# A change to a kernel

A Trainium2 kernel in raw Bass. Each change is traced through the code before it is run; then its result is given, and at the end why.

## The inputs

From the reference program:

~~~python
D_MODEL = 1024
BATCH = 1
SEQ = 2048
DEPTH = 1
HEAD_DIM = 64
A_HEADS = 8
B_HEADS = 8
B_KV_HEADS = 2
IDX_HEADS = 4
IDX_DIM = 64
TOPK_MAX = 256
WINDOW = 128
BLOCK = 128
N_BUCKETS = 32
MAX_DISTANCE = 128
D_FF = 3072
CONV_W = 3
LN_EPS = 1e-5
ALPHA = (2 * DEPTH) ** 0.25
BETA = (8 * DEPTH) ** -0.25
A_Q = A_HEADS * HEAD_DIM
A_KV = HEAD_DIM
IDX_Q = IDX_HEADS * IDX_DIM
IDX_K = IDX_DIM
IDX_W = IDX_HEADS
B_Q = B_HEADS * HEAD_DIM
B_KV = B_KV_HEADS * HEAD_DIM
GATE = 2 * D_MODEL
IN_SIZES = (A_Q, A_KV, A_KV, IDX_Q, IDX_K, IDX_W, B_Q, B_KV, B_KV, GATE)
IN_VALUE_SLOTS = (2, 8)
D_IN = sum(IN_SIZES)
SPLIT_POINTS = tuple(int(c) for c in np.cumsum(IN_SIZES)[:-1])
kernel_name = "hybrid_dsa_swa_sink_gated_deepnorm"
_drawn_inputs = setup_inputs
def setup_inputs(seed: int = 0) -> dict:
    key = jax.random.key(seed)
    ks = jax.random.split(key, 16)
    f32 = jnp.float32
    nrm = lambda k, shape, s: jax.random.normal(k, shape, f32) * s
    col_scale = jnp.concatenate([
        jnp.full((n,), BETA if idx in IN_VALUE_SLOTS else 1.0, f32)
        for idx, n in enumerate(IN_SIZES)])
    return {
        "x": nrm(ks[0], (BATCH, SEQ, D_MODEL), 1.0),
        "w_in": nrm(ks[1], (DEPTH, D_MODEL, D_IN), D_MODEL ** -0.5) * col_scale,
        "w_pa": nrm(ks[2], (DEPTH, A_Q, D_MODEL), A_Q ** -0.5 * BETA),
        "w_pb": nrm(ks[3], (DEPTH, B_Q, D_MODEL), B_Q ** -0.5 * BETA),
        "w_o": nrm(ks[4], (DEPTH, D_MODEL, D_MODEL), D_MODEL ** -0.5 * BETA),
        "attn_sinks": nrm(ks[5], (DEPTH, B_HEADS), 0.5),
        "rel_bias": nrm(ks[6], (N_BUCKETS, A_HEADS + B_HEADS), 0.5),
        "ln1_g": 1.0 + nrm(ks[7], (DEPTH, D_MODEL), 0.02),
        "ln1_b": nrm(ks[8], (DEPTH, D_MODEL), 0.02),
        "w_up": nrm(ks[9], (DEPTH, D_MODEL, 2 * D_FF), D_MODEL ** -0.5 * BETA),
        "conv_w": nrm(ks[10], (DEPTH, CONV_W, 2 * D_FF), CONV_W ** -0.5),
        "conv_b": nrm(ks[11], (DEPTH, 2 * D_FF), 0.02),
        "w_down": nrm(ks[12], (DEPTH, D_FF, D_MODEL), D_FF ** -0.5 * BETA),
        "ln2_g": 1.0 + nrm(ks[13], (DEPTH, D_MODEL), 0.02),
        "ln2_b": nrm(ks[14], (DEPTH, D_MODEL), 0.02),
    }
def setup_inputs(seed=0):
    import zlib
    import numpy as np
    out = dict(_drawn_inputs(seed))
    spreads = {}
    factors = {'w_pa': 4.281,
     'w_pb': 3.557,
     'w_o': 2.741,
     'attn_sinks': 29.528,
     'rel_bias': 7.048,
     'ln1_g': 7.754,
     'ln1_b': 8.184,
     'conv_b': 8.0,
     'ln2_g': 7.512,
     'ln2_b': 7.876}
    for name, (base, spread) in spreads.items():
        noise = np.random.default_rng([zlib.crc32(name.encode()), seed]).standard_normal(out[name].shape)
        drawn = base * np.exp(spread * noise) if base else spread * noise
        out[name] = __import__('jax').numpy.asarray(drawn.astype(out[name].dtype))
    for name, factor in factors.items():
        out[name] = (out[name] * factor).astype(out[name].dtype)
    return out
~~~

## The kernel

This version passes the check below. Parts that the changes do not touch are left out, as marked.

~~~python
from contextlib import ExitStack
import concourse.bass as bass
from concourse import mybir
ALU = mybir.AluOpType
ACT = mybir.ActivationFunctionType
AX = mybir.AxisListType
F32 = mybir.dt.float32
F32R = mybir.dt.float32r
BF16 = mybir.dt.bfloat16
I32 = mybir.dt.int32
P = 128
SEQ, DM, DH = 2048, 1024, 64
NB = SEQ // P
KT = DM // P
HEADS = 8
# ... lines 16 to 18 left out
DFF = 3072
FT = DFF // P
# ... lines 21 to 27 left out
CH = 512
NCH = SEQ // CH
BAND = 384
class Stage:
# ... lines 32 to 36 left out
    def __exit__(self, *a):
        done = self.ctx.__exit__(*a)
# ... lines 39 to 41 left out
    def sb(self, name, shape, dt):
        return self.ctx.enter_context(self.nc.sbuf_tensor(f"{self.name}_{name}", shape, dt))
    def ps(self, name, shape, dt=F32):
        return self.ctx.enter_context(self.nc.psum_tensor(f"{self.name}_{name}", shape, dt))
# ... lines 46 to 50 left out
def f32(ap):
    return ap.bitcast(F32)
# ... lines 53 to 56 left out
def stage_front(nc, xt, w_idx, w_main, rel, onehot, zt, mask, bands, ident, sca, khh, near, nearq, kva):
    with Stage(nc, "frt") as s:
# ... lines 59 to 61 left out
        M, NA = len(blocks), 5
# ... lines 63 to 69 left out
        def first(name, shape, dt):
            return early.enter_context(nc.sbuf_tensor(f"frt_{name}", shape, dt))
        xr = first("xr", [P, 2, KT, CH], F32)
# ... lines 73 to 106 left out
        S = {n: s.sem(n) for n in names}
# ... lines 108 to 123 left out
        plan = [("x", 0, 0), ("iw", 0, 0), ("x", 0, 1), ("iw", 1, 0), ("x", 1, 0), ("x", 1, 1)]
# ... lines 125 to 287 left out
        def _(act):
            counts = 0
            for op, j, k in plan:
# ... lines 291 to 322 left out
                elif op == "evict":
                    act.wait_ge(S["mm"], j + 1)
                    if j >= RO:
                        act.wait_ge(S[f"st{j % RO}"], 16 * (j // RO))
# ... lines 327 to 336 left out
        def _(dve):
# ... lines 338 to 343 left out
            def low_x(i, h):
                a, kk = i % 2, slice(4 * h, 4 * h + 4)
                dve.wait_ge(S["xhd"], 2 * i + h + 1)
                dve.tensor_tensor(xl[:, a, kk, :], xr[:, a, kk, :], f32(xh[:, a, kk, :]), ALU.subtract).then_inc(S["xld"], 1)
            def low_columns(c, t):
                dve.wait_ge(S["iev"], 3 * c + t + 1)
                if t < 2:
                    even, odd = qst[:, c % 2, 2 * t, :], qst[:, c % 2, 2 * t + 1, :]
                    dve.tensor_tensor(even[DH:P], acc[0:DH, t, :], f32(even[0:DH]), ALU.subtract)
                    dve.tensor_tensor(odd[DH:P], acc[DH:P, t, :], f32(odd[DH:P]), ALU.subtract).then_inc(S["iq"], 1)
                else:
                    cs = slice(c * CH, (c + 1) * CH)
                    dve.wait_ge(S["kz"], 1)
                    dve.tensor_tensor(klo[0:DH, cs], acc[0:DH, t, :], f32(khh[0:DH, cs]), ALU.subtract).then_inc(S["iq"], 1)
            def accumulate(g):
# ... lines 359 to 365 left out
                dve.tensor_scalar(o, rl[:, 0, 0:w], wi[:, n, 0:1], None, ALU.mult).then_inc(S["dd"], 1)
                for h in range(1, IDX_HEADS):
                    dve.wait_ge(S["rd"], IDX_HEADS * g + h + 1)
                    dve.wait_ge(S["dd"], IDX_HEADS * g + h)
                    dve.scalar_tensor_tensor(o, rl[:, h, 0:w], wi[:, n, h:h + 1], o, ALU.mult, ALU.add).then_inc(S["dd"], 1)
# ... lines 371 to 373 left out
            def begin():
# ... lines 375 to 384 left out
                dve.wait_ge(S["dv"], link(dve.tensor_scalar(neg1[:], neg[:], 1.0, None, ALU.mult)))
# ... lines 386 to 390 left out
            def turn(t):
# ... lines 392 to 402 left out
                dve.wait_ge(S["dv"], link(dve.tensor_tensor(dif[:], cnt[:], lim[:], ALU.subtract)))
                dve.wait_ge(S["dv"], link(dve.tensor_tensor(dif[:], dif[:], side[:], ALU.mult)))
# ... lines 405 to 419 left out
            def keep(i):
# ... lines 421 to 426 left out
                dve.wait_ge(S["dv"], link(dve.scalar_tensor_tensor(sel[:, 0:w], rank[:, 0:w], need[:, i:i + 1], eq[:, 0:w], ALU.is_le, ALU.mult)))
                dve.wait_ge(S["dv"], link(dve.tensor_tensor(sel[:, 0:w], sel[:, 0:w], gt[:, 0:w], ALU.add)))
                dve.tensor_scalar(src.bitcast(BF16)[:, 0:w], sel[:, 0:w], -1.0, -NEG, ALU.add, ALU.mult).then_inc(S["mkd"], 1)
# ... lines 430 to 434 left out
            for op, j, k in plan:
                if op == "x" and j < 4:
                    low_x(j, k)
                elif op == "iw":
                    kk = slice(4 * j, 4 * j + 4)
                    dve.wait_ge(S["iwh"], j + 1)
                    dve.tensor_tensor(il[:, kk, :], ir[:, kk, :], f32(ih[:, kk, :]), ALU.subtract).then_inc(S["iwl"], 1)
# ... lines 442 to 446 left out
                elif op == "wt":
                    dve.wait_ge(S["tr"], j + 1)
                    dve.tensor_scalar(wi[:, 4 * j:4 * j + 4, :], acc[:, 3, 0:4 * IDX_HEADS].rearrange("p (n h) -> p n h", n=4),
                                      IDX_HEADS ** -0.5 * DH ** -0.5, None, ALU.mult).then_inc(S["wiv"], 1)
# ... lines 451 to 524 left out
ORDER = "0 w 1 w 2 w 3 w 4 w 5 w 6 w 7 w 8 w 9 w 10 w 11 w 12 w 13 14 w 15 w w"
def stage_rest(nc, zt, mask, sinks, yt, ident, near, nearq, kva, pf, plo, phi, own, y, den, M,
               x_in, w_pa, w_pb, w_o, ln1_g, ln1_b, x1, w_up, conv_w, conv_b, w_down, ln2_g, ln2_b, out):
    with Stage(nc, "rs") as s:
        NQ, PS, LAG = 4, 4, 3
        local = iter(range(NB))
        seq = [(1, next(local)) if o == "w" else (0, int(o)) for o in ORDER.split()]
        index = {b: i for i, b in enumerate(seq)}
        pairs = [2 if kind else n + 1 for kind, n in seq]
        first = [sum(pairs[:b]) for b in range(len(seq) + 1)]
# ... lines 535 to 544 left out
        names = ("lsn", "rnd", "kr", "kdone", "tp", "tpe", "vdone", "bhd", "bl0", "bl1", "c0", "c1", "c2", "cmd", "cst",
                 "lq0", "lq1", "lm0", "lm1", "lm2", "lb0", "lb1", "qr", "qd", "kh", "kd", "vt", "vh", "vd", "sqd", "sqr", "dvl",
                 "mmd", "nm", "q2d", "std", "ex", "ph", "pl", "pv", "eva", "evd", "rc", "yd", "st0", "st1")
        S = {n: s.sem(f"a_{n}") for n in names}
        NQ, TQ, TB, R = 4, CH, 4, 3
        NU = NQ * KT
        NH, TH = 4, CH
        NS = FT
# ... lines 553 to 557 left out
        woh, wor, wol, mh, mf, ml, xr, gb1, yh, yr, yl = (M[n] for n in ("woh", "wor", "wol", "mh", "mf", "ml", "xr", "gb1", "yh", "yr", "yl"))
        ph, pr, pl, sg = ([M[f"{n}{i}"] for i in range(R)] for n in ("ph", "pr", "pl", "sg"))
        acc, ur, uh, ul = ([M[f"{n}{i}"] for i in range(2)] for n in ("acc", "ur", "uh", "ul"))
        xh, xl, hh, hl, dr, dh, dl, c = (M[n] for n in ("xh", "xl", "hh", "hl", "dr", "dh", "dl", "c"))
        gb2, cw, cb, halo = (M[n] for n in ("gb2", "cw", "cb", "halo"))
        names = ("wr", "ws", "yld0", "yld1", "yr", "ys", "pr", "ps", "sgd", "ab", "md", "mr", "mu", "mo", "rd1", "dvl", "gb1",
                 "mhd", "ms1", "pw1", "od1", "gd",
                 "tr", "xhd", "xld", "cl", "gb2", "ul0", "ul1", "uhd", "uld", "dl0", "dl1", "dhd", "dsd", "um", "cs", "cv",
                 "ge", "hm", "hr", "hs", "dm", "da", "ms2", "pw2", "od2", "so0", "so1")
        T = {n: s.sem(n) for n in names}
        wl = [s.sem(f"wl{m}") for m in range(KT)]
        pld, gl = ([s.sem(f"{n}{i}") for i in range(R)] for n in ("pld", "gl"))
# ... lines 570 to 576 stand in the diff
        for q in range(NH):
            for t in range(NS):
                ffn_plan.append(("up", q, t))
# ... lines 580 to 586 left out
        widest = index[0, NB - 1]
        last_block = len(seq) - 1
        done_by = max(index[kind, n] for kind in range(2) for n in range(TQ // P))
        def tops_of(b):
            kind, n = seq[b]
            if kind:
                return [(h, 0) for h in range(0, HEADS, 2)]
            return [(h, c) for h in range(HEADS) for c in range(-(-(n + 1) * P // CH))]
        plan, later, pend = [], [], []
        for b, (kind, n) in enumerate(seq):
            pend.append([("q", b, 0)] + ([("kv", b, 0), ("vt", b, 0)] if kind else [])
# ... lines 598 to 600 left out
        def is_ready(op, b):
            n = seq[b][1]
            if op == "q":
                return b == len(asked) and (not asked or tick > asked[b - 1])
            if op == "kv":
                return n < 2 or nv >= first[index[1, n - 2] + 1]
# ... lines 607 to 613 left out
        while nv < len(steps):
            room, left = [], 2.2
            cur = steps[nl][0] if nl < len(steps) else len(seq)
            for b in range(min(len(seq), cur + NQ)):
                while pend[b] and left > 0.3 and is_ready(pend[b][0][0], b):
                    op, _, x = pend[b].pop(0)
                    if op == "q" or op == "kv":
                        asked[b] = tick
                        plan.append((op, b, x))
# ... lines 623 to 631 left out
                    else:
                        left -= 0.2 + (0.5 if seq[b][0] else min(CH, (seq[b][1] + 1) * P - x[1] * CH) / 1024.0)
            can = nl < len(steps) and not pend[steps[nl][0]] and spread_at[steps[nl][0]] + 1 < tick
            if can:
                plan.append(("logits", *steps[nl]))
                nl += 1
            plan += room[:1]
            if nv < (nl - LAG if can else nl):
                b, i = steps[nv]
                plan.append(("values", b, (i, 0)))
                plan += room[1:2]
                plan.append(("values", b, (i, 1)))
# ... lines 644 to 657 stand in the diff
            later = later[2:]
            tick += 1
        plan += later
        users, where = [], {}
        for op, b, x in plan:
# ... lines 663 to 667 left out
        top_end = [1 + max(top_no[("top", b, x)] for x in tops_of(b)) for b in range(len(seq))]
        q_order = [b for op, b, x in plan if op == "q"]
        assert q_order == list(range(len(seq)))
        @block.sync
        def _(sp):
            def load_queries(b):
                kind, n = seq[b]
                c0 = C_QB if kind else C_QA
# ... lines 676 to 681 left out
                if not kind and n >= 2:
                    if n >= 5:
                        sp.wait_ge(S["std"], first[index[0, n - 3] + 1])
# ... lines 685 to 695 left out
            def load_unit(u):
# ... lines 697 to 703 left out
                for a in range(2):
                    r0 = C_G + a * DM + m * P
                    sp.dma_start(sg[u % R][:, a, :], zt[r0:r0 + P, q * TQ:(q + 1) * TQ]).then_inc(gl[u % R], 16)
            def load_y(q):
                if q:
                    sp.wait_ge(T["ab"], KT * q)
                for a in range(2):
                    sp.dma_start(yr[:, a], yt[a, :, q * TQ:(q + 1) * TQ].rearrange("(k p) t -> p k t", p=P)).then_inc(T[f"yld{a}"], 16)
            def load_res(v):
                sp.dma_start(xr[:, v % TB, :], x_in[v * P:(v + 1) * P, :]).then_inc(x0[v % TB], 16)
            def load_out(m):
                sp.dma_start(wor[:, :, m * P:(m + 1) * P], w_o[:, m * P:(m + 1) * P].rearrange("(k p) f -> p k f", p=P)).then_inc(wl[m], 16)
            def store_mid(q, t):
                v = TB * q + t
                sp.wait_ge(T["od1"], v + 1)
                sp.dma_start(x1[v * P:(v + 1) * P, :], xr[:, t, :]).then_inc(st[t], 16)
# ... lines 720 to 725 left out
            def load_up(k):
                sp.dma_start(ur[k % 2][:], w_up[k % NS]).then_inc(T[f"ul{k % 2}"], 16)
            def load_down(p):
# ... lines 729 to 734 stand in the diff
                    sp.wait_ge(S[f"st{i}"], 16 * sum(1 for b in range(done_by + 1) if b % 2 == i))
                load_y(0)
                load_unit(0)
                sp.wait_ge(S["std"], first[-1])
# ... lines 739 to 741 left out
            sp.dma_start(snk[:], sinks.rearrange("(o h) -> o h", o=1).broadcast_to([P, HEADS])).then_inc(S["lsn"], 16)
# ... lines 743 to 746 left out
            for op, b, x in plan:
                if op == "q" and b + 2 < len(seq):
                    load_queries(b + 2)
                elif op == "vt" and seq[b][1] + 2 < NB:
                    load_near(seq[b][1] + 2)
# ... lines 752 to 765 stand in the diff
                    if q and m == 0:
                        store_mid(q - 1, 0)
                        store_mid(q - 1, 1)
                    if u + R < NU:
# ... lines 770 to 773 left out
                    if q and 2 <= m < 2 + TB:
                        sp.wait_ge(st[m - 2], 16 * q)
                        load_res(TB * q + m - 2)
# ... lines 777 to 787 stand in the diff
            load_up(0)
            sp.wait_ge(T["md"], NU)
            for j in range(3):
                sp.dma_start(cw[:, j], conv_w[j].rearrange("(a t p) -> p a t", p=P, a=2), allow_slow_non_contiguous=True).then_inc(T["cl"], 16)
            sp.dma_start(cb[:], conv_b.rearrange("(a t p) -> p a t", p=P, a=2), allow_slow_non_contiguous=True).then_inc(T["cl"], 16)
            load_up(1)
            store_mid(NQ - 1, 0)
            store_mid(NQ - 1, 1)
            sp.wait_ge(T["uld"], 1)
            load_up(2)
            sp.wait_ge(T["mo"], NB)
# ... lines 799 to 802 left out
            store_mid(NQ - 1, 2)
            store_mid(NQ - 1, 3)
            for t in range(TB):
                sp.wait_ge(st[t], 16 * NQ)
            for i, v in enumerate((ln2_g, ln2_b)):
                sp.dma_start(gb2[:, i, :], v.broadcast_to([P, DM])).then_inc(T["gb2"], 16)
# ... lines 809 to 834 left out
        def _(pool):
# ... lines 836 to 848 left out
            pool.tensor_tensor(blo[:, 0], near[:, 0], f32(bhi[:, 0]), ALU.subtract).then_inc(S["bl0"], 1)
# ... lines 850 to 860 left out
            pool.memset(cms[:, 0:1], 0.0).then_inc(S["c2"], 1)
            pool.wait_ge(S["c2"], 10)
            pool.memset(f32(klb[DH:P, 0:5]), 0.0).then_inc(S["c2"], 1)
# ... lines 864 to 884 stand in the diff
                pool.tensor_tensor(rstd2[:, t:t + 1], mv2[:, t, 1:2], mhalf[:], ALU.pow).then_inc(T["pw2"], 1)
        @block.scalar
        def _(act):
            def round_near(kind):
                if kind:
                    act.wait_ge(S["rnd"], 3)
                act.activation(bhi[:, kind], near[:, kind], ACT.Copy).then_inc(S["bhd"], 1)
            for half in range(2):
                act.activation(khh[half * DH:(half + 1) * DH], kva[0:DH], ACT.Copy).then_inc(S["kr"], 1)
            def queries(b):
                act.wait_ge(S[f"lq{b % 2}"], 32 * (b // 2 + 1))
                if b >= NQ:
                    act.wait_ge(S["std"], first[b - NQ + 1])
                act.activation(qst[:, b % NQ, :], kr[:, b % 2, :], ACT.Copy, scale=SCALE).then_inc(S["qr"], 1)
                act.activation(q2[:, b % NQ, :], kr[:, b % 2, :], ACT.Copy, scale=SCALE).then_inc(S["qr"], 1)
            def window_keys(n):
                act.wait_ge(S[f"lb{n % 2}"], 96 * (n // 2 + 1))
                if n >= 2:
                    act.wait_ge(S["std"], first[index[1, n - 2] + 1])
                act.activation(khb[:, n % 2], kbr[:, n % 2, 0], ACT.Copy)
                act.activation(khb[:, 2 + n % 3], kbr[:, n % 2, 1], ACT.Copy).then_inc(S["kh"], 1)
            def window_values(n):
                act.wait_ge(S["vt"], n + 1)
                if n >= 2:
                    act.wait_ge(S["pv"], first[index[1, n - 2] + 1])
# ... lines 910 to 912 left out
            def exponential(k):
# ... lines 914 to 919 left out
                if k >= PS:
                    act.wait_ge(S["pv"], k - PS + 1)
# ... lines 922 to 924 left out
            def evict(b):
                act.wait_ge(S["pv"], first[b + 1])
                if b >= 2:
                    act.wait_ge(S[f"st{b % 2}"], 16 * (b // 2))
# ... lines 929 to 933 left out
                last.then_inc(S["eva"], 1)
# ... lines 935 to 939 left out
            def weights(u):
                act.wait_ge(pld[u % R], 32 * (u // R + 1))
                act.activation(ph[u % R][:], pr[u % R][:], ACT.Copy).then_inc(T["pr"], 1)
                act.wait_ge(gl[u % R], 32 * (u // R + 1))
                act.activation(sg[u % R][:], sg[u % R][:], ACT.Sigmoid).then_inc(T["sgd"], 1)
            def inputs(q):
                if q:
                    act.wait_ge(T["ab"], KT * q)
                else:
                    act.wait_ge(S["pv"], first[widest + 1])
                for a in range(2):
                    act.wait_ge(T[f"yld{a}"], 16 * (q + 1))
                    act.activation(yh[:, a], yr[:, a], ACT.Copy).then_inc(T["yr"], 1)
            for op, b, x in plan:
# ... lines 954 to 960 left out
                elif op == "kv":
                    window_keys(seq[b][1])
                elif op == "vt":
                    window_values(seq[b][1])
# ... lines 965 to 978 stand in the diff
                    for o in out_at[m] if q == 0 else ():
                        act.wait_ge(wl[o], 16)
                        act.activation(woh[:, :, o * P:(o + 1) * P], wor[:, :, o * P:(o + 1) * P], ACT.Copy).then_inc(T["wr"], 1)
# ... lines 982 to 985 left out
                if q + 1 < NQ:
                    inputs(q + 1)
            def round_up(k):
                act.wait_ge(T[f"ul{k % 2}"], 16 * (k // 2 + 1))
# ... lines 990 to 995 stand in the diff
            def round_x(q, g):
                b, half = g // 2, g % 2
# ... lines 998 to 1000 left out
            def centre(k, a):
# ... lines 1002 to 1004 left out
                act.activation(c[:, k % 2, a, :], up(k, a), ACT.Identity, scale=cw[:, 2, a, k % NS:k % NS + 1],
                               bias=cb[:, a, k % NS:k % NS + 1]).then_inc(T["cs"], 1)
            def gate(k):
# ... lines 1008 to 1012 left out
                act.activation(hh[:, k % RH, :], c[:, k % 2, 0, :], ACT.Copy).then_inc(T["hr"], 1)
# ... lines 1014 to 1016 left out
            act.wait_ge(T["mo"], NB)
# ... lines 1018 to 1034 left out
        def _(dve):
# ... lines 1036 to 1041 left out
            def low_values():
                for t in range(4):
                    dve.wait_ge(S["tpe"], t + 1)
                    src = banks[:, t * CH:(t + 1) * CH].rearrange("p (n c) -> p n c", n=4)
                    dve.tensor_tensor(vlo[:, 4 * t:4 * t + 4, 0:DH], src[:, :, DH:P], f32(vhi[:, 4 * t:4 * t + 4, 0:DH]),
                                      ALU.subtract).then_inc(S["vdone"], 1)
            dve.tensor_copy(bq[:, 0], nearq[:, 0]).then_inc(S["rnd"], 1)
            dve.tensor_copy(idb[:], ident[:]).then_inc(S["cst"], 1)
            dve.tensor_scalar(own[0:HEADS].rearrange("p (h q) -> p h q", h=HEADS),
                              ident[0:HEADS, 0:HEADS].rearrange("p (h o) -> p h o", o=1).broadcast_to([HEADS, HEADS, P]),
                              -1.0, None, ALU.mult).then_inc(S["cst"], 1)
            dve.tensor_copy(bq[:, 1], nearq[:, 1]).then_inc(S["rnd"], 1)
            dve.wait_ge(S["cst"], 2)
            def prepare():
                dve.wait_ge(S["lsn"], 16)
                dve.tensor_copy(near[0:1, 1, 1, :].rearrange("p (h q) -> p h q", h=HEADS),
                                snk[0:1].rearrange("p (h o) -> p h o", o=1).broadcast_to([1, HEADS, P])).then_inc(S["rnd"], 1)
                dve.wait_ge(S["kr"], 1)
                dve.tensor_tensor(klo[0:DH], kva[0:DH], f32(khh[0:DH]), ALU.subtract).then_inc(S["kdone"], 1)
                low_values()
                dve.tensor_copy(idr[:], ident[:]).then_inc(S["cst"], 1)
                dve.tensor_copy(irep[:].rearrange("p (a b) -> p a b", a=4),
                                ident[:].rearrange("p (a b) -> p a b", a=1).broadcast_to([P, 4, P])).then_inc(S["cst"], 1)
                dve.wait_ge(S["bhd"], 2)
                dve.tensor_tensor(blo[:, 1], near[:, 1], f32(bhi[:, 1]), ALU.subtract).then_inc(S["bl1"], 1)
            def top(b, x):
                kind, n = seq[b]
# ... lines 1069 to 1088 left out
            def negmax(b):
                kind, n = seq[b]
                dve.wait_ge(S["sqr"], top_end[b])
                if kind:
# ... lines 1093 to 1095 left out
            def spread(b):
                dve.wait_ge(S["nm"], b + 1)
                src = sq[0:HEADS, where[("spread", b, 0)] % 2, 0:P]
                dve.tensor_tensor(q2[DH:DH + HEADS, b % NQ, :].rearrange("p (h q) -> p h q", h=HEADS),
                                  src.rearrange("p (o q) -> p o q", o=1).broadcast_to([HEADS, HEADS, P]),
                                  own[0:HEADS].rearrange("p (h q) -> p h q", h=HEADS), ALU.mult).then_inc(S["q2d"], 1)
            def evict(b):
                dve.wait_ge(S["pv"], first[b + 1])
                if b >= 2:
                    dve.wait_ge(S[f"st{b % 2}"], 16 * (b // 2))
                oe = ov[:, CH:QW].rearrange("p (a e q) -> p a e q", a=2, e=2)
                for e in range(2):
                    rows = slice(e * DH, (e + 1) * DH)
# ... lines 1109 to 1114 stand in the diff
                ties += 1
                ins.then_inc(T["dvl"], 1)
                dve.wait_ge(T["dvl"], ties)
# ... lines 1118 to 1127 stand in the diff
                dve.wait_ge(T["sgd"], u + 1)
                b = 4 * (q % 2) + 2 * (u % 2)
                for a in range(2):
                    dve.tensor_tensor(sg[u % R][:, a, :], ps[:, b + a, :], sg[u % R][:, a, :], ALU.mult).then_inc(T["gd"], 1)
# ... lines 1132 to 1135 left out
            def low_mix(u):
                m = u % KT
                dve.wait_ge(T["mr"], u + 1)
                dve.tensor_tensor(ml[:, m, :], mf[:, m, :], f32(mh[:, m, :]), ALU.subtract).then_inc(T["mu"], 1)
            def spread_of(o, stat, mv, b, done):
# ... lines 1141 to 1144 left out
                dve.tensor_scalar(mv[:, b, 1:2], mv[:, b, 1:2], EPS, None, ALU.add).then_inc(T[done], 1)
            def moments1(q, t):
                v, o = TB * q + t, xr[:, t, :]
# ... lines 1148 to 1150 left out
                dve.scalar_tensor_tensor(o, o, ALPHA, ps[:, b:b + 2, :].rearrange("p a b -> p (a b)"), ALU.mult, ALU.add).then_inc(T["rd1"], 1)
                dve.wait_ge(T["rd1"], v + 1)
                spread_of(o, stat1, mv1, t, "ms1")
            def norm1(q, t):
                v, o = TB * q + t, xr[:, t, :]
                dve.wait_ge(T["pw1"], v + 1)
                tie(dve.scalar_tensor_tensor(o, o, mv1[:, t, 0:1], gb1[:, 0, :], ALU.subtract, ALU.mult))
                dve.scalar_tensor_tensor(o, o, rstd1[:, t:t + 1], gb1[:, 1, :], ALU.mult, ALU.add).then_inc(T["od1"], 1)
            def low_up(k):
# ... lines 1160 to 1162 left out
                dve.tensor_tensor(ul[k % 2][:], ur[k % 2][:], f32(uh[k % 2][:]), ALU.subtract).then_inc(T["uld"], 1)
            def low_down(p):
                dve.wait_ge(T["dhd"], p + 1)
                dve.tensor_tensor(dl[:, p % 2], dr[:, p % 2], f32(dh[:, p % 2]), ALU.subtract).then_inc(T["dsd"], 1)
            def low_x(q, g):
# ... lines 1168 to 1170 left out
                dve.tensor_tensor(xl[:, dst, b * P:(b + 1) * P], ps[:, g % 4, :].rearrange("p (j f) -> p j f", j=4),
                                  f32(xh[:, dst, b * P:(b + 1) * P]), ALU.subtract).then_inc(T["xld"], 1)
            def conv(k, a):
# ... lines 1174 to 1184 left out
                dve.scalar_tensor_tensor(o[:, 2:TH], src[:, 0:TH - 2], w0, o[:, 2:TH], ALU.mult, ALU.add).then_inc(T["cv"], 1)
            def value(k):
# ... lines 1187 to 1189 left out
                dve.tensor_tensor(g, g, c[:, k % 2, 1, :], ALU.mult).then_inc(T["hm"], 1)
                dve.wait_ge(T["hr"], k + 1)
                dve.tensor_tensor(hl[:, k % RH, :], g, f32(hh[:, k % RH, :]), ALU.subtract).then_inc(T["hs"], 1)
            def add_down(q, g, ch, blocks):
                p = 2 * (q * NG + g) + ch
                for b in blocks:
                    o = acc[q % 2][:, b, ch * CH:(ch + 1) * CH]
                    dve.wait_ge(T["dm"], TB * p + b + 1)
                    if g == 0:
                        dve.scalar_tensor_tensor(o, o, ALPHA, ps[:, 4 + b, :], ALU.mult, ALU.add).then_inc(T["da"], 1)
# ... lines 1200 to 1204 left out
            def norm2(q, b):
# ... lines 1206 to 1208 left out
                dve.scalar_tensor_tensor(o, o, rstd2[:, b:b + 1], gb2[:, 1, :], ALU.mult, ALU.add).then_inc(T["od2"], 1)
# ... lines 1210 to 1216 left out
            for op, b, x in plan:
                kind, n = seq[b]
                if op == "q":
                    dve.wait_ge(S["qr"], 2 * (b + 1))
                    dve.scalar_tensor_tensor(qst[DH:P, b % NQ, :], kr[DH:P, b % 2, :], SCALE, f32(qst[DH:P, b % NQ, :]),
                                             ALU.mult, ALU.subtract).then_inc(S["qd"], 1)
                elif op == "kv":
                    dve.wait_ge(S["kh"], n + 1)
                    dve.tensor_tensor(klb[0:DH, n % 2], kbr[0:DH, n % 2, 0], f32(khb[0:DH, n % 2]), ALU.subtract)
                    dve.tensor_tensor(klb[0:DH, 2 + n % 3], kbr[0:DH, n % 2, 1], f32(khb[0:DH, 2 + n % 3]), ALU.subtract).then_inc(S["kd"], 1)
                elif op == "vt":
                    src = sq[:, where[(op, b, x)] % 2, 0:2 * P].rearrange("p (v g d) -> p v g d", v=2, g=2)
                    dve.wait_ge(S["vh"], n + 1)
                    dve.tensor_tensor(vlb[:, n % 2, :, 0:DH], src[:, 0], f32(vhb[:, n % 2, :, 0:DH]), ALU.subtract)
                    dve.tensor_tensor(vlb[:, 2 + n % 3, :, 0:DH], src[:, 1], f32(vhb[:, 2 + n % 3, :, 0:DH]), ALU.subtract).then_inc(S["vd"], 1)
# ... lines 1232 to 1234 left out
                    negmax(b)
                    if b == 0:
                        prepare()
# ... lines 1238 to 1255 stand in the diff
                    u = KT * q + m
                    if (m > 1 or (m == 1 and q == 0)) and u + 1 < NU:
                        weights(u + 1)
                    for o in out_at[m] if q == 0 else ():
                        dve.wait_ge(T["wr"], o + 1)
                        dve.tensor_tensor(wol[:, :, o * P:(o + 1) * P], wor[:, :, o * P:(o + 1) * P], f32(woh[:, :, o * P:(o + 1) * P]),
# ... lines 1262 to 1272 stand in the diff
                norm1(q, 1)
                if q + 1 < NQ:
                    weights(KT * (q + 1) + 1)
# ... lines 1276 to 1281 left out
                if q + 1 < NQ:
                    weights(KT * (q + 1) + 2)
# ... lines 1284 to 1292 left out
            for op, q, x in ffn_plan:
                if op == "turn":
                    low_x(q, x)
                elif op == "up":
# ... lines 1297 to 1306 left out
                    if q and x < TB:
                        if q == 1 and x == 0:
                            dve.wait_ge(T["gb2"], 32)
# ... lines 1310 to 1314 left out
            for b in range(TB):
# ... lines 1316 to 1319 left out
                dve.scalar_tensor_tensor(o, o, rstd2[:, b:b + 1], gb2[:, 1, :], ALU.mult, ALU.add).then_inc(T["od2"], 1)
        @block.tensor
        def _(pe):
# ... lines 1323 to 1330 left out
            def bank(u):
                r = where[u]
                if r >= 2:
# ... lines 1334 to 1338 left out
                    else:
                        pe.wait_ge(S["vd"], seq[b][1] + 1)
                return r % 2
            def top(b, x):
                kind, n = seq[b]
# ... lines 1344 to 1366 left out
            def operands(b, i):
                kind, n = seq[b]
# ... lines 1369 to 1373 left out
            def logits(b, i):
                kind, n = seq[b]
# ... lines 1376 to 1411 left out
            def values(b, i, g):
                k = first[b] + i
                kind, n = seq[b]
# ... lines 1415 to 1421 left out
                if i == 0 and b:
                    if g == 0:
                        pe.wait_ge(S["eva"], b)
                    else:
                        pe.wait_ge(S["evd"], b)
# ... lines 1427 to 1432 left out
                if g:
                    last.then_inc(S["pv"], 1)
# ... lines 1435 to 1465 left out
            def products(u):
# ... lines 1467 to 1473 left out
                for a in range(2):
                    pe.wait_ge(T["ys"], 2 * q + a + 1)
# ... lines 1476 to 1505 left out
            def fall(q, g, ch, blocks):
# ... lines 1507 to 1510 left out
                if p == 0:
                    pe.wait_ge(T["rd1"], NB)
# ... lines 1513 to 1551 left out
            pe.wait_ge(S["ex"], first[-1])
            for q in range(NQ):
                for m in range(KT):
                    products(KT * q + m)
                if q == 0:
                    pe.wait_ge(S["eva"], len(seq))
                    pe.wait_ge(S["evd"], len(seq))
# ... lines 1559 to 1583 left out
def build(nc, x, xt, w_idx, w_main, w_pa, w_pb, w_o, attn_sinks, rel_bias, ln1_g, ln1_b, w_up, conv_w, conv_b, w_down, ln2_g, ln2_b,
# ... lines 1585 to 1588 left out
    yt = nc.dram_tensor("yt", (2, HEADS * DH, SEQ), F32).ap()
    x1 = nc.dram_tensor("x1", (SEQ, DM), F32).ap()
    turns = ExitStack()
    def alias(*specs):
        held = [turns.enter_context(nc.sbuf_tensor(name, shape, dt)) for name, shape, dt in specs]
        turns.close()
        return held
    with nc.sbuf_tensor("ident", [P, P], F32) as ident:
# ... lines 1597 to 1604 left out
        def place(name, kb, shape, dt):
            if kb:
                turns.enter_context(nc.sbuf_tensor(f"before_{name}", [P, int(256 * kb)], F32))
            M[name] = turns.enter_context(nc.sbuf_tensor(f"m_{name}", shape, dt))
            turns.close()
        M = {}
        for name, kb, shape, dt in [
# ... lines 1612 to 1615 left out
                ("bq", 147.5, [P, 2, HEADS, 2 * P], BF16), ("cm", 155.5, [P, 2 * P], BF16), ("cms", 156, [P, P], BF16),
                ("idb", 156.25, [P, P], BF16), ("idr", 156.5, [P, P], F32R), ("irep", 157.5, [P, CH], BF16),
                ("junk", 159, [P, 2, CH], BF16), ("mx", 161, [P, 2, HEADS, NCH], F32),
# ... lines 1619 to 1627 stand in the diff
                ("sg0", 201.75, [P, 2, CH], F32), ("sg1", 152, [P, 2, CH], F32), ("sg2", 156, [P, 2, CH], F32),
                ("stat1", 160, [P, 4, 2, 6], F32), ("stat2", 160.25, [P, 4, 2, 6], F32), ("mv1", 160.5, [P, 4, 2], F32),
                ("mv2", 160.75, [P, 4, 2], F32), ("rstd1", 161, [P, 4], F32), ("rstd2", 161.25, [P, 4], F32), ("mhalf", 161.5, [P, 1], F32),
                ("yr", 161.75, [P, 2, 4, CH], F32), ("yl", 161.75, [P, 2, 4, CH], F32R), ("yh", 177.75, [P, 2, 4, CH], F32R),
# ... lines 1632 to 1640 stand in the diff
        sca, = alias(("sca", [P, area], F32))
        near, nearq = alias(("near", [P, 2, 2, QW], F32), ("nearq", [P, 2, HEADS, 2 * P], F32))
        pf, = alias(("pf", [P, 4, QW], F32))
        plo, phi, own = alias(("plo", [P, 4, QW], F32R), ("phi", [P, 4, QW], F32R), ("own", [P, QW], F32))
        with nc.sbuf_tensor("area", [P, area], F32):
            khh, = alias(("khh", [P, SEQ], F32R))
            kva, = alias(("kva", [P, SEQ], F32))
            y, den = alias(("y", [P, 2, 4, P], F32), ("den", [P, 2, 4, P], F32))
            with nc.sbuf_tensor("strip", [P, SEQ], F32):
                stage_front(nc, xt, w_idx, w_main, rel_bias, onehot, zt, mask, bands, ident, sca, khh, near, nearq, kva)
                stage_rest(nc, zt, mask, attn_sinks[0], yt, ident, near, nearq, kva, pf, plo, phi, own, y, den, M,
                           x[0], w_pa[0], w_pb[0], w_o[0], ln1_g, ln1_b, x1, w_up[0], conv_w[0], conv_b[0], w_down[0], ln2_g, ln2_b, out[0])
# ... lines 1653 to 1700 left out
~~~

## The check

Each version is built for the chip and then run in the instruction-level simulator with its race detector on. The run must end, and the outputs must be finite and agree with the reference within bounds. A version can fail by a data race, a semaphore race, a deadlock, NaN or inf, wrong values, a read of memory that it has not written, or a refusal by the build. The simulator fills memory that was never written with NaN and refuses most reads of bytes that still belong to an earlier tile.

## Change 1, to the kernel above

~~~diff
--- before.py
+++ after.py
@@ -570,7 +570,8 @@
         x0, st = ([s.sem(f"{n}{i}") for i in range(TB)] for n in ("x0", "st"))
         ax = [[s.sem(f"ax{i}{b}") for b in range(TB)] for i in range(2)]
         NF = TB * (NP - 2)
-        out_at = [(), (), (0,), (1,), (2,), (3,), (4, 5), (6, 7)]
+        out_at = [(), (), (0,), (1, 2), (3,), (4, 5), (6,), (7,)]
+        invert_at = {0: (0, 1), 1: (2, 3), KT + 2: (4,), KT + 3: (5,), KT + 4: (6,), KT + 5: (7,)}
         def up(k, a):
             return ps[:, 2 * (k % 2) + a, :]
         ffn_plan = []
@@ -644,14 +645,15 @@
                 plan += room[2:]
                 nv += 1
                 if i == pairs[b] - 1:
+                    done = [("invert", b, a) for a in range(4)] + [("scale", b, 0)]
+                    if b == len(seq) - 1:
+                        plan += held
                     plan.append(("finish", b, 0))
-                    done = [("invert", b, a) for a in range(4)] + [("scale", b, 0)]
-                    if b == len(seq) - 2:
-                        held = done
-                    elif b == len(seq) - 1:
-                        later += held + done
-                    else:
+                    if b < len(seq) - 3:
                         later += done
+                    elif b == len(seq) - 3:
+                        later += done[:2]
+                        held = done[2:]
             else:
                 plan += room[1:]
             plan += later[:2]
@@ -729,6 +731,10 @@
                 g, ch = p // 2 % NG, p % 2
                 sp.dma_start(dr[:, ch], w_down[g * G * P:(g + 1) * G * P, ch * CH:(ch + 1) * CH]
                              .rearrange("(i p) d -> p i d", p=P)).then_inc(T[f"dl{ch}"], 16)
+            def store_y(b):
+                kind, n = seq[b]
+                sp.wait_ge(S["yd"], b + 1)
+                sp.dma_start(yt[kind, :, n * P:(n + 1) * P].rearrange("(a p) q -> p a q", p=P), y[:, b % 2]).then_inc(S[f"st{b % 2}"], 16)
             def begin_tail():
                 sp.wait_ge(S["std"], first[widest + 1])
                 for i in (0, 1):
@@ -752,14 +758,9 @@
                 elif op == "values" and b == widest and x == (NB - 1, 1):
                     begin_tail()
                 elif op == "scale":
-                    kind, n = seq[b]
-                    sp.wait_ge(S["yd"], b + 1)
-                    sp.dma_start(yt[kind, :, n * P:(n + 1) * P].rearrange("(a p) q -> p a q", p=P), y[:, b % 2]).then_inc(S[f"st{b % 2}"], 16)
-            sp.wait_ge(S["st0"], 16 * NB)
-            sp.wait_ge(S["st1"], 16 * NB)
+                    store_y(b)
+            sp.wait_ge(S["pv"], first[-1])
             load_out(0)
-            for m in range(1, 4):
-                load_out(m)
             for q in range(NQ):
                 for m in range(KT):
                     u = KT * q + m
@@ -777,11 +778,19 @@
                         if q == 2:
                             load_rows(0, m - 2)
                     if q == 0:
-                        if m < 4:
-                            load_out(m + 4)
-                            load_res(m)
-                        elif m < 6:
-                            sp.dma_start(gb1[:, m - 4, :], (ln1_g, ln1_b)[m - 4].broadcast_to([P, DM])).then_inc(T["gb1"], 16)
+                        for o in ((1,), (2, 3), (4,), (5,), (6,), (7,))[m] if m < 6 else ():
+                            load_out(o)
+                        if m == 2:
+                            store_y(last_block - 1)
+                        if m >= 4:
+                            load_res(m - 4)
+                        if m >= 6:
+                            sp.dma_start(gb1[:, m - 6, :], (ln1_g, ln1_b)[m - 6].broadcast_to([P, DM])).then_inc(T["gb1"], 16)
+                    elif q == 1 and m == 6:
+                        store_y(last_block)
+                if q + 2 == NQ:
+                    for i in (0, 1):
+                        sp.wait_ge(S[f"st{i}"], 16 * NB)
                 if q + 1 < NQ:
                     load_y(q + 1)
             sp.wait_ge(T["ab"], NU)
@@ -864,21 +873,26 @@
             pool.wait_ge(S["c2"], 11)
             pool.memset(f32(klb[DH:DH + HEADS]), 1.0).then_inc(S["c2"], 1)
             pool.wait_ge(S["c2"], 12)
+            def scale(b):
+                pool.wait_ge(S["eva"], b + 1)
+                pool.wait_ge(S["evd"], b + 1)
+                pool.wait_ge(S["rc"], 4 * (b + 1))
+                pool.tensor_tensor(y[:, b % 2], y[:, b % 2], den[:, b % 2], ALU.mult).then_inc(S["yd"], 1)
             for op, b, x in plan:
                 if op == "logits":
                     k = first[b] + x
                     pool.wait_ge(S["ph"], k + 1)
                     pool.tensor_tensor(plo[:, k % PS, :], pf[:, k % PS, :], f32(phi[:, k % PS, :]), ALU.subtract).then_inc(S["pl"], 1)
                 elif op == "scale":
-                    pool.wait_ge(S["eva"], b + 1)
-                    pool.wait_ge(S["evd"], b + 1)
-                    pool.wait_ge(S["rc"], 4 * (b + 1))
-                    pool.tensor_tensor(y[:, b % 2], y[:, b % 2], den[:, b % 2], ALU.mult).then_inc(S["yd"], 1)
+                    scale(b)
+            scale(last_block - 1)
             pool.wait_ge(T["mhd"], 1)
             for v in range(NB):
                 t = v % TB
                 pool.wait_ge(T["ms1"], v + 1)
                 pool.tensor_tensor(rstd1[:, t:t + 1], mv1[:, t, 1:2], mhalf[:], ALU.pow).then_inc(T["pw1"], 1)
+                if v == TB - 1:
+                    scale(last_block)
             for v in range(NB):
                 t = v % TB
                 pool.wait_ge(T["ms2"], v + 1)
@@ -965,14 +979,17 @@
                 elif op == "logits":
                     exponential(first[b] + x)
                 elif op == "finish":
+                    if b == last_block:
+                        weights(1)
                     evict(b)
-                    if b == last_block - 1:
+                    if b == last_block - 2:
                         inputs(0)
+                    elif b == last_block - 1:
                         weights(0)
             for q in range(NQ):
                 for m in range(KT):
                     u = KT * q + m
-                    if u + 1 < NU and (m != 1 or q == 0):
+                    if u and u + 1 < NU and (m != 1 or q == 0):
                         weights(u + 1)
                     if q and m == 0:
                         weights(u + 2)
@@ -990,6 +1007,9 @@
                 act.activation(uh[k % 2][:], ur[k % 2][:], ACT.Copy).then_inc(T["uhd"], 1)
             def round_down(p):
                 act.wait_ge(T[f"dl{p % 2}"], 16 * (p // 2 + 1))
+                if p == 0:
+                    for t in range(TB):
+                        act.wait_ge(st[t], 16 * NQ)
                 if p >= 2:
                     act.wait_ge(T["dm"], TB * (p - 1))
                 act.activation(dh[:, p % 2], dr[:, p % 2], ACT.Copy).then_inc(T["dhd"], 1)
@@ -1109,6 +1129,12 @@
                     dve.tensor_copy(den[rows, b % 2, 2:4], oe[DH:P, :, e, :])
                     last = dve.tensor_copy(y[rows, b % 2, 2:4], oe[0:DH, :, e, :])
                 last.then_inc(S["evd"], 1)
+            def invert(b, x):
+                if x < 2:
+                    dve.wait_ge(S["eva"], b + 1)
+                else:
+                    dve.wait_ge(S["evd"], b + 1)
+                dve.reciprocal(den[:, b % 2, x], den[:, b % 2, x]).then_inc(S["rc"], 1)
             ties = 0
             def tie(ins):
                 nonlocal ties
@@ -1118,10 +1144,9 @@
             def weights(u):
                 dve.wait_ge(T["pr"], u + 1)
                 dve.tensor_tensor(pl[u % R][:], pr[u % R][:], f32(ph[u % R][:]), ALU.subtract).then_inc(T["ps"], 1)
-            def inputs(q):
-                for a in range(2):
-                    dve.wait_ge(T["yr"], 2 * q + a + 1)
-                    dve.tensor_tensor(yl[:, a], yr[:, a], f32(yh[:, a]), ALU.subtract).then_inc(T["ys"], 1)
+            def low_rows(q, a):
+                dve.wait_ge(T["yr"], 2 * q + a + 1)
+                dve.tensor_tensor(yl[:, a], yr[:, a], f32(yh[:, a]), ALU.subtract).then_inc(T["ys"], 1)
             def gates(u):
                 q, m = u // KT, u % KT
                 dve.wait_ge(T["ab"], u + 1)
@@ -1238,18 +1263,16 @@
                 elif op == "spread":
                     spread(b)
                 elif op == "finish":
+                    if b == last_block - 1:
+                        low_rows(0, 0)
+                    elif b == last_block:
+                        weights(1)
                     evict(b)
                     if b == last_block - 1:
-                        inputs(0)
+                        low_rows(0, 1)
                         weights(0)
-                    elif b == last_block:
-                        weights(1)
                 elif op == "invert":
-                    if x < 2:
-                        dve.wait_ge(S["eva"], b + 1)
-                    else:
-                        dve.wait_ge(S["evd"], b + 1)
-                    dve.reciprocal(den[:, b % 2, x], den[:, b % 2, x]).then_inc(S["rc"], 1)
+                    invert(b, x)
             dve.memset(mhalf[:], -0.5).then_inc(T["mhd"], 1)
             for q in range(NQ):
                 for m in range(KT):
@@ -1262,11 +1285,14 @@
                                           ALU.subtract).then_inc(T["ws"], 1)
                     if q == 0 or m > 1:
                         gates(u)
+                        for x in invert_at.get(u, ()):
+                            invert(last_block - 1 + x // 4, x % 4)
                         low_mix(u)
                 if q == 0:
                     dve.wait_ge(T["gb1"], 32)
                 if q + 1 < NQ:
-                    inputs(q + 1)
+                    low_rows(q + 1, 0)
+                    low_rows(q + 1, 1)
                 moments1(q, 0)
                 moments1(q, 1)
                 norm1(q, 0)
@@ -1619,9 +1645,9 @@
                 ("mm8", 161.25, [P, 2, HEADS], F32), ("snk", 161.5, [P, HEADS], F32),
                 ("khh", 161.75, [P, SEQ], F32R), ("klo", 169.75, [P, SEQ], F32R), ("vhi", 177.75, [P, NB, P], F32R),
                 ("vlo", 185.75, [P, NB, P], F32R), ("msk", 193.75, [P, 3, SEQ], BF16),
-                ("woh", 0, [P, KT, DM], F32R), ("wor", 32, [P, KT, DM], F32), ("wol", 32, [P, KT, DM], F32R),
+                ("woh", 0, [P, KT, DM], F32R), ("wor", 96, [P, KT, DM], F32), ("wol", 96, [P, KT, DM], F32R),
                 ("mh", 64, [P, KT, CH], F32R), ("mf", 80, [P, KT, CH], F32), ("ml", 80, [P, KT, CH], F32R),
-                ("xr", 96, [P, 4, DM], F32), ("gb1", 112, [P, 2, DM], F32), ("acc0", 120, [P, 4, DM], F32),
+                ("xr", 48, [P, 4, DM], F32), ("gb1", 128, [P, 2, DM], F32), ("acc0", 32, [P, 4, DM], F32),
                 ("ph0", 193.75, [P, 2, 4, P], F32R), ("ph1", 136, [P, 2, 4, P], F32R), ("ph2", 140, [P, 2, 4, P], F32R),
                 ("pr0", 197.75, [P, 2, 4, P], F32), ("pr1", 144, [P, 2, 4, P], F32), ("pr2", 148, [P, 2, 4, P], F32),
                 ("pl0", 197.75, [P, 2, 4, P], F32R), ("pl1", 144, [P, 2, 4, P], F32R), ("pl2", 148, [P, 2, 4, P], F32R),
@@ -1632,9 +1658,9 @@
                 ("xh", 161.75, [P, KT, CH], F32R), ("xl", 177.75, [P, KT, CH], F32R), ("acc1", 84, [P, 4, DM], F32),
                 ("ur0", 136, [P, 2, KT, P], F32), ("uh0", 144, [P, 2, KT, P], F32R), ("ul0", 152, [P, 2, KT, P], F32R),
                 ("ur1", 193.75, [P, 2, KT, P], F32), ("uh1", 0, [P, 2, KT, P], F32R), ("ul1", 8, [P, 2, KT, P], F32R),
-                ("hh", 16, [P, 6, CH], F32R), ("hl", 28, [P, 6, CH], F32R), ("dr", 40, [P, 2, 3, CH], F32),
-                ("dh", 52, [P, 2, 3, CH], F32R), ("dl", 64, [P, 2, 3, CH], F32R), ("c", 76, [P, 2, 2, CH], F32),
-                ("gb2", 100, [P, 2, DM], F32), ("cw", 201.75, [P, 3, 2, FT], F32), ("cb", 202.75, [P, 2, FT], F32),
+                ("hh", 16, [P, 6, CH], F32R), ("hl", 100, [P, 6, CH], F32R), ("dr", 112, [P, 2, 3, CH], F32),
+                ("dh", 48, [P, 2, 3, CH], F32R), ("dl", 64, [P, 2, 3, CH], F32R), ("c", 76, [P, 2, 2, CH], F32),
+                ("gb2", 128, [P, 2, DM], F32), ("cw", 201.75, [P, 3, 2, FT], F32), ("cb", 202.75, [P, 2, FT], F32),
                 ("halo", 203.75, [P, 2, 2, FT, 2], F32)]:
             place(name, kb, shape, dt)
         area = 9600
~~~

### Trace

1. Hunks in order.
 - `out_at` is re-spread and `invert_at` is new.
 - The plan keeps only blocks up to `len(seq)-3`. Block 29's last two inverts and its scale become `held`.
 - `store_y` is a helper. The two full `st0`/`st1` waits leave the place before `load_out(0)`, and a `pv` wait replaces them.
 - SP spreads `load_out`, `load_res`, the `gb1` loads, `store_y(30)` and `store_y(31)` over q=0 and q=1. The full `st0`/`st1` waits return after the m loop of q=2.
 - Pool: `scale(30)` comes after the plan, and `scale(31)` after v=3.
 - ACT: `weights(1)` and `inputs(0)` move. `round_down(0)` waits on all `st[t]`.
 - DVE: `invert` is a helper and `low_rows` is split.
 - SBUF (KiB): `wor`/`wol` 96, `xr` 48, `gb1` 128, `acc0` 32, `hl` 100, `dr` 112, `dh` 48, `gb2` 128.

2. Block numbers. `ORDER` gives 0..12 each followed by w (indices 0-25), then 13@26, 14@27, w13@28, 15@29, w14@30, w15@31. So `widest`=29 and `last_block`=31. `pairs` is 16 for block 29, and 2 each for blocks 30 and 31.

3. Does every block keep four inverts and one scale, in order? Up to 28 they come from `later`. Block 29 puts inverts 0,1 in `later` and inverts 2,3 plus scale in `held`, placed before finish 31. Block 30 inverts run at u=0 (x 0,1) and u=1 (x 2,3). Block 31 inverts run at u=10,11,12,13, where m=2..5 of q=1, so the `m > 1` branch is taken. `rc` reaches 120, 124, 128 in block order, as `scale(b)` waits `4 * (b + 1)`. Closed.

4. Deadlock at finish 31? `evict(31)` waits `st1` >= 16*15, which is odd blocks 1..29. `store_y(29)` sits at the scale op before finish 31. It needs `yd` 30, thus the held inverts, which DVE meets before finish 31. DVE at finish 30 waits `yr` 1 first. ACT's `inputs(0)` ran at finish 29 and needs `load_y(0)`, which `begin_tail` issues before its wait for `first[-1]`. No cycle.

5. `weights(1)` on ACT now precedes `evict(31)`. It needs `pld[1]`; the issue of `load_unit(1)` is probably in lines 739-741, left out. It writes `ph1` at 136-140 without the wait `pv >= first[-1]` in front. The attention tenant of 136-140 is in lines 1612-1615, left out. The unit load follows `std >= first[-1]`, so logits operands are finished, but a values operand there would not be. This stays unsettled. Counts hold: `if u and` drops the old `weights(1)`, so `pr` is still 1, 2, 3.

6. Pool and SP late order. `scale(30)` waits `rc` 124, given at u=1; SP's `store_y(30)` comes at q=0, m=2. `scale(31)` follows the v=3 power and waits `rc` 128, from u=13. SP asks for it at u=14, after issuing up to `load_unit(17)`. The v=4 power is needed only after q=1. No cycle shows.

7. Output weights. SP loads o=0 first, then (1), (2,3), (4), (5), (6), (7) at m=0..5. ACT uses 0 at m=2, 1,2 at m=3, 3 at m=4, 4,5 at m=5, 6 at m=6 and 7 at m=7. Each waits `wl[o]` 16. `gb1` is loaded at m=6,7 and DVE waits 32. Closed by `dve.wait_ge(T["gb1"], 32)`.

8. Removed full `st` waits: are the DRAM reads of `yt` still ordered? `load_y(1)` needs blocks up to index 15 and `load_y(2)` up to 23. `store_y(30)` waits `yd` 31, which follows `evict(30)`, which waited `st0` 16*15. `store_y(31)` follows `evict(31)`, which waited `st1` 16*15. Those cover blocks up to 29. `load_y(3)` is issued after the waits `16 * NB`. RAW on `yt` is closed.

9. The same removed waits also guarded SBUF. Where are `y` and `den`? `place` and `alias` both allocate from the same stack level, since `area = 9600` follows the loop directly. `area` is 9600*4 = 38400 B = 37.5 KiB. Inside it `alias(("y",...), ("den",...))` gives `y` = 2*4*128*4 = 4096 B at 37.5-41.5 and `den` at 41.5-45.5, in the same coordinates as `M`. The old `wor` at 32-64 covered those bytes, and the old waits stood right before `load_out(0)`, which agrees with this placement.

10. New tenants against 37.5-45.5: `wor` 96-128 no, `xr` 48-64 no, `acc0` 32-48 yes. `acc0` row b is 4 KiB: b=1 is 36-40, b=2 is 40-44, b=3 is 44-48. Block 31 has b%2=1, so its `y` half is 39.5-41.5.

11. When is `acc0` written? The SP loop has `if q == 2: load_rows(0, m - 2)` at m=2..5. Row 1 is loaded at q=2, m=3. `store_y(31)` is issued at q=1, m=6 and signals `st1` 16*16. The only visible wait for that value is `if q + 2 == NQ`, after the m loop of q=2, later than all four `load_rows(0, ...)`. Between them SP waits on `st[m - 2]`, which counts mid stores, a different list from `S["st1"]`. The `yd` 32 wait covers Pool's use of `y` and `den`, but not the DMA's own read of `y`.

12. Does the common SP queue order the two DMAs? The Trainium skill's "DMA: Bandwidth & Descriptors" page says completion is not FIFO per issuing engine and that the completion semaphore is the ordering an author has. It adds that within one engine's queue an earlier descriptor has finished reading when a later one completes, and that the semaphore increment is strongly ordered per engine. With both DMAs on 128 partitions, silicon may well be benign here, through the later `store_mid(1, ...)` completions. That chain rests on engine spraying, not on a wait for the store's own semaphore. The old code waited on `st0`/`st1` itself. The body of `load_rows` lies in lines 720-725, left out; the change does not alter it.

13. Remaining overlays. `dh` 48-60 lies over `xr`; `round_down(0)` waits all `st[t]` at 16*NQ. `gb2` 128-136 lies over `gb1`; its load follows the same waits, which follow `od1`. `dr` 112-124 and `hl` 100-112 lie over `wol`; their old places 40-52 and 28-40 also lay over `wol`, so the same last reader applies. `hl` is produced from FFN products that TensorE runs after its output products, and TensorE completes matmuls in order. For `dr`, SP waits `mo` NB; the load line is in 799-802, left out. `acc1` 84-100 now touches `wol` 96-100; its load is left out too.

14. Weighing. Counts, inverts and store order hold. The fault found is the store of block 31 reading `y` at 39.5-41.5 while `load_rows(0, 1)` and `load_rows(0, 2)` write `acc0` over it, with the `st1` wait placed only afterwards. It is present on every schedule as a missing order. The unseen tenant under `ph1` is a second possible race. The forecast is a data race, with doubt about how the detector treats DMAs of one queue.

Verdict before the run: it fails with a data race (chance of passing: 36 in 100).

### Result

The version passed the check. It also gave the right result on a Trainium2 chip.

## Why change 1 passed

A near version deadlocked:

~~~text
DeadlockException: Deadlock detected!
simulate(): machine quiescent with 9 timeline(s) still parked — deadlock:
  Core 0: DVE waits for SP, SP waits for DVE.
  Core 0: DVE is stuck at I-14252 (EventSemaphore, just before kernel.py:1149): rs_gb1 (Sem164) is 0 and must be >= 32. SP I-7848 (DMACopy, kernel.py:788) would add 16, but comes 8 instructions after I-7835, where SP is stuck; 1 more instruction would add to it.
  Core 0: SP is stuck at I-7835 (DMACopy, kernel.py:721): rs_od1 (Sem168) is 0 and must be >= 1. DVE I-14279 (TensorScalarPtr, kernel.py:1183) would add 1, but comes 16 instructions after I-14252, where DVE is stuck; 15 more instructions would add to it.
[cut]
~~~

From that version to this one:

~~~diff
--- before.py
+++ after.py
@@ -785,6 +785,6 @@
                         if m >= 4:
                             load_res(m - 4)
-                    elif q == 1 and m < 2:
-                        sp.dma_start(gb1[:, m, :], (ln1_g, ln1_b)[m].broadcast_to([P, DM])).then_inc(T["gb1"], 16)
+                        if m >= 6:
+                            sp.dma_start(gb1[:, m - 6, :], (ln1_g, ln1_b)[m - 6].broadcast_to([P, DM])).then_inc(T["gb1"], 16)
                     elif q == 1 and m == 6:
                         store_y(last_block)
~~~

The loads of `gb1` (`ln1_g` and `ln1_b`) were moved in the code, and the load order on SP is where this could most easily break. DVE runs `dve.wait_ge(T["gb1"], 32)` after the q=0 loop, before `moments1(0, 0)` and `norm1(0, 0)`. SP reaches `store_mid(q - 1, 0)` at q=1, m=0, and that waits `od1` >= 1, which only `norm1(0, 0)` gives. So both `gb1` loads must be issued before SP enters q=1. The lines `if m >= 6:` with `gb1[:, m - 6, :]` do so at q=0, m=6 and 7, giving 2 * 16 = 32.

The near version issued them under `elif q == 1 and m < 2`, behind that store. Its message names the cycle: DVE stuck with `rs_gb1` 0, SP stuck with `rs_od1` 0. The deciding rule comes from the code and the message: a load queued behind a wait on its own consumer never issues.

The place the trace feared is also closed. `load_rows(0, m - 2)` follows `sp.wait_ge(st[m - 2], 16 * q)`, which is 32 at q=2. `store_mid(1, 0)` and `store_mid(1, 1)` are issued after `store_y(last_block)`. Per the Trainium skill's DMA page, a later completion on an engine's queue means earlier descriptors there have finished reading. That the transfers use the same 16 engines is likely from their 128-partition shapes.

The trace in hindsight. The forecast was wrong. Step 14 called the overlap of `acc0` and `y` "a missing order". Step 11 had dismissed `sp.wait_ge(st[m - 2], 16 * q)` as "a different list", assuming that only the store's own semaphore can order its read of `y`. Step 12 then found the right chain and set it aside. At q=2, m=3 the waits on `st[0]` and `st[1]` at 32 both stand before the row 1 load, and the mid stores behind them were issued after the store of block 31. Only a finished read of `y` is needed there, not a landed write, and that is what the skill page grants.

Step 7 closed the `gb1` move by quoting `dve.wait_ge(T["gb1"], 32)`. A consumer's wait shows what must arrive, not that the producer can reach its load. The check needed was SP's order: both loads at m=6 and 7 of q=0, before `store_mid(q - 1, 0)` waits on `od1`.

To carry over. When a load is moved along an issuing queue, compare it with the first wait on that queue that needs the load's consumer. When new bytes overlie a store's source, check whether a waited-for later DMA on the same queue and the same engines already proves the read finished.
